# A change to a kernel

A Trainium2 kernel in raw Bass. Each change is traced through the code before it is run; then its result is given, and at the end why.

## The inputs

From the reference program:

~~~python
D_MODEL = 1024
BATCH = 1
SEQ = 1024
DEPTH = 1
DEC_BATCH = 8
DEC_SEQ = 1
PAST_LEN = 4096
PAGE_SIZE = 128
ATTN_WIDTH = D_MODEL // 2
POOL_WIDTH = D_MODEL - ATTN_WIDTH
N_HEADS = 8
HEAD_DIM = ATTN_WIDTH // N_HEADS
POOL_WINDOWS = (2, 4, 8, 16)
N_POOL_GROUPS = len(POOL_WINDOWS)
POOL_GROUP_DIM = POOL_WIDTH // N_POOL_GROUPS
POOL_STATE_LEN = max(POOL_WINDOWS) - 1
D_FF = -(-8 * D_MODEL // 768) * 256
IN_COLS = 3 * ATTN_WIDTH + N_HEADS + POOL_WIDTH
QBLOCK = 128
DEEPNORM_ALPHA = (2.0 * DEPTH) ** 0.25
DEEPNORM_BETA = (8.0 * DEPTH) ** -0.25
LN_EPS = 1e-5
NEG_INF = -1e30
kernel_name = "hymba_fox_poolformer_deepnorm_step"
~~~

The reference program's inputs, by name, type and shape:

~~~text
x_prompt: float32 [1, 1024, 1024]
x_sample: float32 [8, 1, 1024]
cache_k: float32 [1, 320, 128, 8, 64]
cache_v: float32 [1, 320, 128, 8, 64]
cache_logf: float32 [1, 320, 128, 8]
state_pool: float32 [1, 8, 15, 512]
page_table: int32 [8, 32]
w_in: float32 [1, 1024, 2056]
b_f: float32 [1, 8]
w_pool: float32 [1, 4, 128, 128]
pool_scale: float32 [1, 512]
w_o: float32 [1, 1024, 1024]
ln1_g: float32 [1, 1024]
ln1_b: float32 [1, 1024]
w_gate: float32 [1, 1024, 2816]
w_up: float32 [1, 1024, 2816]
w_down: float32 [1, 2816, 1024]
ln2_g: float32 [1, 1024]
ln2_b: float32 [1, 1024]
~~~

## The kernel

This version passes the check below. Parts that the changes do not touch are left out, as marked.

~~~python
from contextlib import ExitStack
import numpy as np
import concourse.bass as bass
from concourse import mybir
F32 = mybir.dt.float32
F32R = mybir.dt.float32r
I32 = mybir.dt.int32
U32 = mybir.dt.uint32
ALU = mybir.AluOpType
ACT = mybir.ActivationFunctionType
AX = mybir.AxisListType
P = 128
# ... lines 13 to 15 left out
RT = ROWS // P
NB = 8
H = 8
HD = 64
AW = H * HD
PAIRS = H // 2
STEPS = 2 * RT
GROUPS = 4
STATE = 15
NPAGE = 32
# ... lines 26 to 36 left out
SCALE = HD ** -0.5
# ... lines 38 to 51 left out
TILES = list(range(3 * PAIRS)) + [3 * PAIRS + g for g in reversed(range(GROUPS))]
CATORDER = (0, 1, 2, 7, 6, 5, 3, 4)
CATPRE = 4
# ... lines 55 to 62 stand in the diff
        steps = [(n, m, k) for n in positions for m in range(3) for k in range(KC)]
        at = 0
        for c in range(2 * STEPS):
            to = len(steps) * sum(share[:c + 1]) // sum(share)
            chunks[p, c] = steps[at:to]
            for n, m, k in steps[at:to]:
                last[n] = STEPS * p + c // 2
# ... lines 70 to 73 left out
MIXSLOT = {STEPS * (PAIRS - 1) + 8: 3, STEPS * (PAIRS - 1) + 11: 2, STEPS * (PAIRS - 1) + 14: 1}
PAIR = 2
NPAIR = FT // PAIR
def segments():
    order = [("G", 0)]
    for j in range(NPAIR):
        order += [("U", 2 * j), ("G", 2 * j + 1), ("U", 2 * j + 1)]
# ... lines 81 to 89 left out
END["G", 0] = BEGIN["U", 0] + KC // 2
# ... lines 91 to 117 left out
ESLOTS = [x for x in range(8, 48) if x % STEPS not in (0, 1, 11, 12, 13)]
# ... lines 119 to 143 left out
LNVEC2 = BEGIN["U", FT - 1] + 2
LAST = max(SAMPLE2 + 8, NORM2 + 2 * RT + 4)
def weight_order():
    order = [("G", 0, 0), ("U", 0, 0)]
    for j in range(NPAIR):
        f = 2 * j
        if j >= 1:
            order += [("U", f, END["U", f - 1])]
        order += [("G", f + 1, END["G", f]), ("D", f, END["D", j - 1] if j >= 1 else END["G", 0])]
        order += [("U", f + 1, END["U", f]), ("D", f + 1, END["U", f])]
        order += [("G", f + 2, END["G", f + 1])] if j + 1 < NPAIR else []
    return order
WORDER = weight_order()
WTILE = {(kind, f): e for e, (kind, f, _) in enumerate(WORDER)}
class Chain:
    def __init__(self, eng, sem):
        self.eng, self.sem, self.n = eng, sem, 0
# ... lines 161 to 166 left out
def build(nc, t):
    ctx = ExitStack()
    with ctx:
        def sb(name, shape, dt=F32):
            return ctx.enter_context(nc.sbuf_tensor(name, shape, dt))
        def sem(name):
            return ctx.enter_context(nc.semaphore(name))
# ... lines 174 to 176 left out
        WH = sb("WH", [P, WS, D], F32R)
        WL = sb("WL", [P, WS, D], F32R)
        R2 = sb("R2", [P, 6, D], F32R)
# ... lines 180 to 187 stand in the diff
        GB = sb("GB", [P, NPAGE, H])
        PDN = sb("PDN", [P, 2, 4, 32])
        PN = sb("PN", [P, H])
# ... lines 191 to 194 left out
        psc = sb("psc", [P, GROUPS])
# ... lines 196 to 222 left out
        XH, XL = (part[:].rearrange("p (k n) -> p k n", n=XS) for part in (XHS, XLS))
        YH, YL = (part[:, X1:].rearrange("p (k n) -> p k n", n=D) for part in (XHS, XLS))
# ... lines 225 to 232 left out
        def output_weights(m):
            if m in (2, OC):
                lo = [WH[:, 2, :], WL[:, 2, :]]
                hi = [R2[:, 4, :], R2[:, 5, :]]
            else:
                part = (WH, WL) if m in (0, 3) else (R2, R2)
                at = 2 * (m == 1)
                hi = [part[0][:, r, :] for r in range(2)]
                lo = [part[1][:, at + r, :] for r in range(2)]
            return [[x.rearrange("p (k n) -> p k n", n=HALF) for x in part] for part in (hi, lo)]
        def raw_weight(e):
            return (e + 2) % WS
        def weight_slot(kind, f):
            if kind == "D":
                return (WH[:, 2, :], WL[:, 2, :]) if f % 2 == 0 else (R2[:, 4, :], R2[:, 5, :])
# ... lines 248 to 251 left out
        TB = PSM[:, 4:6, :].rearrange("p a n -> p (a n)")
        OB = PSM[:, 6, :]
# ... lines 254 to 260 stand in the diff
        PD, PND = PDN[:, 0], PDN[:, 1]
        L = [AR[:, n * D:(n + 1) * D] for n in (0, 1)]
        PT = [AR[:, n * D:(n + 1) * D] for n in (2, 3)]
        NF = [AR[:, n * D:(n + 1) * D] for n in (4, 5)]
# ... lines 265 to 287 left out
        gb = GB[:].rearrange("p t h -> p (t h)")
# ... lines 289 to 316 left out
        CSP = GB[:].rearrange("p t h -> p (t h)").rearrange("p (k n) -> p k n", k=KC)
        hidp = SC[:].rearrange("p t h -> p (t h)").rearrange("p (a k n) -> p a k n", a=2, k=4)
        hsilu, gsum = PR[:, 0:4, :], PR[:, 4:12, :]
        def slots():
            return [(x, *divmod(x, STEPS)) for x in range(SLOTS + 2)]
        order, torder = ["F"], ["F", ("kn", 0)]
        for x, p, s in slots():
            order += [("s", x)] if x < SLOTS else []
# ... lines 325 to 327 left out
            torder += [("t", x - 1)] if 1 <= x <= SLOTS else []
            order += [("w", MIXSLOT[x])] if x in MIXSLOT else []
        U = numbered(order + [("w", 0)])
        T = numbered(torder + [("sn", 0), ("sn", 1), "un"] + [("x1", i) for i in range(RT)])
        O = numbered(["ft", "c", ("q", 0), ("pv", 0), ("q", 1)] + [("pv", n) for n in range(1, SLOTS // 2)] + ["sp", "sw"])
        def pair_rows(p):
            return AO if p in STAGED else ACC[:, p, :]
# ... lines 335 to 340 left out
        def raw_count(e):
            return 16 * sum(raw_slot(n) == raw_slot(e) for n in range(e + 1))
# ... lines 343 to 349 stand in the diff
            sem(n) for n in ("s_full", "s_free", "pt_full", "pt_free", "o_full", "o_free"))
        tb_full, tb_free = sem("tb_full"), sem("tb_free")
# ... lines 352 to 355 left out
        nf_ld = [sem("nf_ld0"), sem("nf_ld1")]
# ... lines 357 to 389 left out
        block = ctx.enter_context(nc.Block())
        @block.sync
        def _(sp):
# ... lines 393 to 410 left out
            def row_bias(p, hh):
                sp.dma_start(NF[hh], negF_d[2 * p + hh:2 * p + hh + 1, :].to_broadcast([P, ROWS])).then_inc(nf_ld[hh], 16)
            entry(0)
            for dst, src in ((wf_raw, t["wf"]), (xs_raw, t["xsT"])):
                sp.dma_start(dst, src).then_inc(xswf_ld, 16)
# ... lines 416 to 422 stand in the diff
                if p == 0:
                    sp.wait_ge(ent_lo, KC + WS + 1)
# ... lines 425 to 446 left out
            for hh in range(2):
                row_bias(0, hh)
# ... lines 449 to 455 stand in the diff
            query_weights(3)
            for x, p, s in slots():
                if x == 6:
                    sp.wait_ge(tb_full, T["g", 1] + 1)
# ... lines 460 to 471 left out
                if s == 8 and p + 1 < PAIRS:
                    sp.wait_ge(s_free, U["s", x - 1] + 1)
                    row_bias(p + 1, 0)
                if s == 0 and 1 <= p < PAIRS:
                    sp.wait_ge(s_free, U["s", x - 1] + 1)
# ... lines 477 to 499 left out
            def weight_tile(e):
                kind, f, _ = WORDER[e]
# ... lines 502 to 509 left out
            sp.wait_ge(s_free, U["s", SLOTS - 1] + 1)
# ... lines 511 to 526 left out
            sp.dma_start(GB[:].rearrange("p t h -> p (t h)"), G_d[0]).then_inc(gb_ld, 16)
# ... lines 528 to 547 left out
            sp.dma_start(GB[:].rearrange("p t h -> p (t h)"), G_d[1]).then_inc(gb_ld, 16)
# ... lines 549 to 560 left out
            for u in range(LAST):
                b, o = divmod(u, WIN)
# ... lines 563 to 603 left out
                if o == G_LOAD and b + 2 < NB:
                    sp.wait_ge(m_max, b + 2)
                    sp.dma_start(GB[:].rearrange("p t h -> p (t h)"), G_d[b + 2]).then_inc(gb_ld, 16)
# ... lines 607 to 628 left out
        @block.gpsimd
        def _(pool):
            link = Chain(pool, pool_chain)
            for tile, value in ((ones, 1.0), (PN, 0.0)):
                pool.memset(tile[:], value).then_inc(consts, 1)
            pool.memset(eps[:], EPS).then_inc(consts, 1)
# ... lines 635 to 649 left out
            def multiply(n):
                b, c = divmod(n, NKP)
# ... lines 652 to 663 left out
            def query_lo(p, hh):
                a, b = slice(64 * hh, 64 * hh + 64), slice(64 - 64 * hh, 128 - 64 * hh)
                pool.wait_ge(conv_hi, 6 * p + 3 * hh + 1)
                pool.tensor_tensor(R2[b, 3 * hh, :], QX[a, :], R2[a, 3 * hh, :].bitcast(F32), ALU.subtract
                                  ).then_inc(conv_lo, 1)
                pool.wait_ge(conv_lo, 6 * p + 3 * hh + 1)
            def key_lo(p, hh, n):
                a, b = slice(64 * hh, 64 * hh + 64), slice(64 - 64 * hh, 128 - 64 * hh)
                pool.wait_ge(conv_hi, 6 * p + 3 * hh + 2)
                pool.tensor_tensor(R2[(a, b)[n], 3 * hh + 2, :], KX[p % 2][a, :], R2[a, 3 * hh + 1, :].bitcast(F32),
                                  ALU.subtract).then_inc(conv_lo, 1)
                pool.wait_ge(conv_lo, 6 * p + 3 * hh + 2 + n)
            def entry_rest(n):
                e = KC + n
                pool.wait_ge(ent_hi, e + 1)
# ... lines 679 to 684 stand in the diff
                    for b in range(NB):
                        pool.dma_start(G_d[b], GT[:, b // 4, (b % 4) * NPAGE * H:(b % 4 + 1) * NPAGE * H]).then_inc(g_st, 16)
                if s in (0, 1) and 1 <= p < PAIRS or s in (11, 12, 13) and p + 1 < PAIRS:
# ... lines 688 to 698 left out
                for n in range(2 * WS, NWT):
                    if ENTRY[n] + 1 == x:
                        entry_rest(n)
# ... lines 702 to 707 stand in the diff
                pool.memset(AR[:, at - 8:at], 0.0).then_inc(pads, 1)
            pool.wait_ge(pads, 2)
            for g in reversed(range(GROUPS)):
# ... lines 711 to 722 left out
                if g + 1 < GROUPS:
                    pool.wait_ge(s_full, U["w", g + 1] + 1)
# ... lines 725 to 728 left out
                ins = pool.tensor_tensor(AR[:, at + 1:at + ROWS], u[:, 1:], u[:, 0:ROWS - 1], ALU.add)
                for n in range(1, g + 1):
                    link(ins)
                    src, dst = WIN_AT[(n + 1) % 2], WIN_AT[n % 2]
                    ins = pool.tensor_tensor(AR[:, dst:dst + ROWS], AR[:, src:src + ROWS],
                                             AR[:, src - 2 ** n:src + ROWS - 2 ** n], ALU.add)
# ... lines 735 to 742 left out
            def rest(e):
                kind, f, _ = WORDER[e]
# ... lines 745 to 748 left out
            for tile, value in ((PND, 0.0), (PD, 1.0)):
                pool.memset(tile, value).then_inc(consts, 1)
# ... lines 751 to 764 left out
            for i in range(RT - 1):
# ... lines 766 to 769 left out
                pool.tensor_tensor(ACC[:, i, cols], ACC[:, i, cols], LB2[:, cols], ALU.add).then_inc(n2_b, 1)
        @block.scalar
        def _(act):
            def entry_hi(e):
# ... lines 774 to 781 left out
                act.copy(dst, WR[:, raw_slot(e), :]).then_inc(ent_hi, 1)
            def keep(n, m):
# ... lines 784 to 786 left out
                elif 3 <= n < 3 * PAIRS:
# ... lines 788 to 790 left out
                    elif kind == 2:
                        act.wait_ge(tb_full, T["vn", p - 1] + 1)
                    elif p >= 2:
                        act.wait_ge(conv_lo, 6 * (p - 2) + 6)
                        act.wait_ge(tb_full, T["kn", p - 2] + 1)
                elif n >= 3 * PAIRS:
                    g = TILES[n] - 3 * PAIRS
                    if g == 0:
                        act.wait_ge(tb_full, T["kn", PAIRS - 1] + 1)
# ... lines 800 to 803 left out
                if m < 2:
                    act.copy(raw_product(n, m), third(n, m)).then_inc(pt_free, 1)
                else:
                    act.copy(SST[:, TILES[n], :], third(n, m)[:, LASTW:])
                    act.copy(raw_product(n, m), third(n, m)[:, 0:LASTW]).then_inc(pt_free, 1)
            def query_hi(p, hh):
                a = slice(64 * hh, 64 * hh + 64)
                act.wait_ge(pt_free, 9 * p + 3)
                if p >= 1:
                    act.wait_ge(s_full, U["s", STEPS * (p - 1) + RT * hh + RT - 1] + 1)
                act.copy(R2[a, 3 * hh, :], QX[a, :]).then_inc(conv_hi, 1)
            def key_hi(p, hh, n):
                a, b = slice(64 * hh, 64 * hh + 64), slice(64 - 64 * hh, 128 - 64 * hh)
                act.wait_ge(pt_free, 9 * p + 6)
                if p >= 1:
                    act.wait_ge(s_full, U["s", STEPS * (p - 1) + RT * hh + RT - 1] + 1)
                act.copy(R2[(a, b)[n], 3 * hh + 1, :], KX[p % 2][a, :]).then_inc(conv_hi, 1)
# ... lines 821 to 825 left out
            def key_rows(p):
                act.wait_ge(tb_full, T["kn", p] + 1)
                if p >= 1:
                    act.wait_ge(kn_st, 16 * p)
                act.copy(KN, TB).then_inc(tb_free, 1)
                store_rows("kn", p)
            def keep_pair(p):
# ... lines 833 to 837 left out
                act.copy(ACC[:, p, :], AO).then_inc(pair_kept, 1)
            def output_hi(m):
# ... lines 840 to 842 left out
                elif m < 3:
                    act.wait_ge(pt_full, 3 * NWT)
                    act.wait_ge(s_full, U["s", SLOTS - 1] + 1)
                else:
                    act.wait_ge(o_full, OUNIT[(0, 0) if m == 3 else (HRT, 1)] + 1)
                hi = (WH[:, 0:2, :], R2[:, 0:2, :], R2[:, 4:6, :], WH[:, 0:2, :], R2[:, 4:6, :])[m]
                act.copy(hi, WR[:, 0:2, :]).then_inc(wo_hi, 1)
            def cat_rows_hi(half, k):
# ... lines 851 to 855 left out
                else:
                    act.wait_ge(s_free, U["w", k - GROUPS] + 1)
                hc = slice(half * HALF, (half + 1) * HALF)
                act.copy(YH[:, k, hc], ACC[:, k, hc]).then_inc(cat_hi, 1)
            act.wait_ge(xswf_ld, 32)
            act.copy(XH[:, :, ROWS:XW], xs_raw.rearrange("p (k n) -> p k n", k=KC)).then_inc(small_hi, 1)
            act.copy(wfH[:].rearrange("p k n -> p (k n)"), wf_raw).then_inc(small_hi, 1)
            entry_hi(0)
            act.wait_ge(ent_hi, 2)
# ... lines 865 to 872 stand in the diff
            act.activation(fb, fa, ACT.Exp, scale=-1.0).then_inc(f_t, 1)
            query_hi(0, 0)
# ... lines 875 to 884 left out
            act.wait_ge(consts, 3)
            act.activation(sd[:, 0, 0:1], eps[:], ACT.Exp)
            for m in range(3):
# ... lines 888 to 900 stand in the diff
                                   ).then_inc(e_done, 1)
                if x == 0:
# ... lines 903 to 910 left out
                if x < SLOTS:
                    for n, m, k in CHUNKS[p, 2 * s]:
                        if k == KC - 1:
# ... lines 914 to 920 stand in the diff
                    act.copy(PT[1][:, 0:w], TB[:, 0:w]).then_inc(tb_free, 1)
                if x == SLOTS - 1:
                    scale_row(x)
                if x < SLOTS:
# ... lines 925 to 927 left out
                if x < SLOTS - 1:
# ... lines 929 to 941 left out
                if x == SLOTS - 3:
# ... lines 943 to 945 left out
                if x == SLOTS - 2:
# ... lines 947 to 954 left out
            def tile_hi(e):
                kind, f, _ = WORDER[e]
# ... lines 957 to 961 left out
                elif kind == "U" and f >= 1:
# ... lines 963 to 967 left out
                act.copy(weight_slot(kind, f)[0], WR[:, raw_weight(e), :]).then_inc(ffn_hi, 1)
# ... lines 969 to 971 left out
            def rows_hi(v):
                act.wait_ge(tb_full, T["x1", v] + 1)
                act.copy(YH[:, :, v * P:(v + 1) * P], TB.rearrange("p (k n) -> p k n", k=KC)).then_inc(x1_hi, 1)
# ... lines 975 to 994 left out
            def hidden_hi(f):
                if f == FT - 1:
                    for half, ready, count, done in ((0, gu_half, 1, hh_half), (1, gu_done, FT, hh_done)):
                        hc = slice(half * HALF, (half + 1) * HALF)
                        act.wait_ge(ready, count)
                        act.copy(R2[:, 2, hc], GU[:, hc]).then_inc(done, 1)
                    return
                act.wait_ge(gu_done, f + 1)
                act.copy(R2[:, 2 * (f % 2), :], GU).then_inc(hh_done, 1)
# ... lines 1004 to 1007 left out
            def factors():
                act.wait_ge(ln2_ld, 32)
                act.wait_ge(silu_done, FT)
                act.copy(GB2, LG2).then_inc(n2_f, 1)
                act.wait_ge(e_var, 2)
                act.copy(BB2, LB2).then_inc(n2_lb, 1)
            def normalize(i):
                if i < RT:
                    act.wait_ge(n2_mean, i + 1)
                    if i == 0:
                        act.wait_ge(hl_done, FT)
                        act.wait_ge(consts, 5)
# ... lines 1020 to 1030 left out
            def sample_partials(g):
# ... lines 1032 to 1037 left out
                act.copy(gu_s[:, 0:n], PSM[:, 7, 0:n]).then_inc(e_gs, 1)
# ... lines 1039 to 1051 left out
            for u in range(LAST):
                b, o = divmod(u, WIN)
# ... lines 1054 to 1063 left out
                for f in range(FT):
                    if END["U", f] + 1 == u:
# ... lines 1066 to 1083 left out
        @block.tensor
        def _(pe):
            def claim(u):
                if u >= 1:
                    pe.wait_ge(s_free, u)
# ... lines 1089 to 1113 left out
            def turn(src, n=RT):
                for i in range(n):
                    ins = pe.transpose(TB[:, i * P:(i + 1) * P], src(i), ident[:])
                return ins
            pe.wait_ge(consts, 1)
            for _ in range(WARM):
# ... lines 1120 to 1122 left out
            for k in range(KC):
# ... lines 1124 to 1129 left out
                for at, (a, b) in enumerate(((0, 0), (1, 0), (0, 1))):
# ... lines 1131 to 1133 left out
                    for m in range(3):
                        ins = pe.matmul(fbank[m], w[a][:, k, :], x[b][:, k, columns(m)],
                                        start=(k == 0 and at == 0), stop=(k == KC - 1 and at == 2))
                        if k == KC - 1 and at == 2 and m >= 1:
                            ins.then_inc((s_full, tb_full)[m - 1], 1)
# ... lines 1139 to 1141 left out
            pe.wait_ge(small_ld, 16 * 7)
# ... lines 1143 to 1145 left out
            for i in range(RT):
                pe.transpose(ob[:, i * H:(i + 1) * H], fz[:, i * P:(i + 1) * P], ident[0:H, 0:H])
            pe.transpose(ob[0:NB, RT * H:(RT + 1) * H], fz[:, ROWS:FRW], ident[0:H, 0:H]).then_inc(ob_full, 1)
# ... lines 1149 to 1181 stand in the diff
                pe.wait_ge(d_done, GROUPS - g)
                ps, at = claim(U["w", g]), window(g)
                pe.wait_ge(mix_ld, 16 * 3)
                for half in range(2):
                    hc = slice(half * HALF, (half + 1) * HALF)
                    ins = pe.matmul(ps[:, hc], WP[:, g, :], AR[:, at + half * HALF:at + (half + 1) * HALF],
# ... lines 1188 to 1214 left out
            for x, p, s in slots():
                if x < SLOTS:
# ... lines 1217 to 1225 left out
                if x in (4, 5):
                    pe.wait_ge(ob_free, O["c"] + 1)
                    claim_tb(T["g", x - 4])
                    turn(lambda h: LS[:, x - 4, h * P:(h + 1) * P]).then_inc(tb_full, 1)
                if s == 1 and p < PAIRS:
                    claim_tb(T["vn", p])
                    pe.wait_ge(pt_free, 9 * p + 9)
                    turn(lambda i: VST[:, i * P:(i + 1) * P]).then_inc(tb_full, 1)
                if s == 11 and p + 1 < PAIRS:
                    claim_tb(T["kn", p + 1])
                    pe.wait_ge(pt_free, 9 * p + 15)
                    turn(lambda i: KX[(p + 1) % 2][:, i * P:(i + 1) * P]).then_inc(tb_full, 1)
                if x < SLOTS:
                    for n, m, k in CHUNKS[p, 2 * s]:
                        product_step(n, m, k)
                if x >= 3 and x % 2:
                    weighted_values(x - 3)
                v = x - 1
# ... lines 1244 to 1250 stand in the diff
                    for n, m, k in CHUNKS[p, 2 * s + 1]:
                        product_step(n, m, k)
                if x >= SLOTS:
                    output_ahead(x - SLOTS + 2)
            def turn_sample(m):
                pe.wait_ge(pt_free, 3 * NWT)
                claim_tb(T["sn", m])
                for j in range(8):
                    ins = pe.transpose(TB[0:NB, j * P:(j + 1) * P], SST[:, 8 * m + j, :], ident[:])
                ins.then_inc(tb_full, 1)
            def sample_states():
# ... lines 1262 to 1268 left out
                for g in range(GROUPS):
                    ins = pe.transpose(TB[0:STATE, g * P:(g + 1) * P], UT[:, g, 0:STATE], ident[:])
                ins.then_inc(tb_full, 1)
# ... lines 1272 to 1280 left out
            def rows_turn(v):
                claim_tb(T["x1", v])
                pe.wait_ge(n1_b, v + 1)
                turn(lambda k: ACC[:, v, k * P:(k + 1) * P]).then_inc(tb_full, 1)
            def maximum(b):
                pe.wait_ge(m_max, b + 1)
                pe.transpose(PSM[0:H, 6, 0:P], mxp[:], ident[:]).then_inc(m_t, 1)
            for n, (m, i) in enumerate(OSTEPS):
                unit = OUNIT[i, OHALF[m]]
                if n not in (0, 2, 3):
                    pe.wait_ge(wo_lo, m + 1)
                    if first_step(m, i):
                        if unit == 1:
                            pe.wait_ge(s_free, len(U))
# ... lines 1295 to 1312 left out
                if n == 26:
                    pe.wait_ge(consts, 4)
                    claim_ob(O["sw"] + 1)
                    for q in range(AW // P):
                        ins = pe.matmul(PSM[:, 6, q * P:(q + 1) * P], PND[:].rearrange("p a n -> p (a n)"), ident[:],
# ... lines 1318 to 1320 left out
            def first_unit(u):
                half, n = divmod(u, KC)
# ... lines 1323 to 1356 left out
            def down_part(j, n, r):
                i, half = n // 2, n % 2
                w = weight_slot("D", 2 * j + r)
                for m, (a, b) in enumerate(PARTS):
                    ins = pe.matmul(PSM[:, 2 + n % 4, :], R2[:, 2 * r + a, i * P:(i + 1) * P],
# ... lines 1362 to 1407 left out
            def to_columns(b):
                pe.wait_ge(am_done, b + 1)
                pe.wait_ge(own_done, b + 1)
                for c in range(AW // P):
                    pe.transpose(PSM[:, 7, 126 * c:126 * c + P], AM[:, c * P:(c + 1) * P], ident[:])
                for a in range(2):
                    ins = pe.matmul(PSM[a * HD:(a + 1) * HD, 7, HALF - 4:], VSD[:, b * HD:(b + 1) * HD], ident[0:H, a:H:2],
                                    start=True, stop=True, skip_group_check=True)
                ins.then_inc(am_full, 1)
            def decode(u):
                b, o = divmod(u, WIN)
# ... lines 1419 to 1464 left out
            def sample_sum(g):
                pe.wait_ge(e_gs, g + 1)
                for i in range(min(4, FT - 4 * g)):
                    ins = pe.transpose(PSM[:, 7, i * P:(i + 1) * P], gu_s[:, i * P:(i + 1) * P], ident[:])
                ins.then_inc(e_sum, 1)
            def sample(u):
# ... lines 1471 to 1475 left out
                if u == TURN1:
                    pe.wait_ge(e_x1, 1)
                    for k in range(KC):
                        ins = pe.transpose(PSM[:, 7, k * NB:(k + 1) * NB], xs1[:, k * P:(k + 1) * P], ident[0:NB, 0:NB])
# ... lines 1480 to 1497 left out
        @block.vector
        def _(dve):
            link = Chain(dve, dve_chain)
            def entry_lo(e):
# ... lines 1502 to 1505 left out
                else:
                    hi, lo = (part[:, max(0, e - 1), 0:ROWS] for part in (XH, XL))
                dve.tensor_tensor(lo, WR[:, raw_slot(e), :], hi.bitcast(F32), ALU.subtract).then_inc(ent_lo, 1)
            def first_query_lo(hh):
                a, b = slice(64 * hh, 64 * hh + 64), slice(64 - 64 * hh, 128 - 64 * hh)
                dve.wait_ge(conv_hi, 3 * hh + 1)
                dve.tensor_tensor(R2[b, 3 * hh, :], QX[a, :], R2[a, 3 * hh, :].bitcast(F32), ALU.subtract
                                  ).then_inc(conv_lo, 1)
            def first_key_lo(hh, n):
                a, b = slice(64 * hh, 64 * hh + 64), slice(64 - 64 * hh, 128 - 64 * hh)
                dve.wait_ge(conv_hi, 3 * hh + 2)
                dve.tensor_tensor(R2[(a, b)[n], 3 * hh + 2, :], KX[0][a, :], R2[a, 3 * hh + 1, :].bitcast(F32),
                                  ALU.subtract).then_inc(conv_lo, 1)
            def reduce_keys(n):
                b, c = divmod(n, NKP)
# ... lines 1521 to 1531 left out
                dve.tensor_reduce(out[:, c * KP:(c + 1) * KP, :].rearrange("p j h -> p (j h)"),
                                  keys.rearrange("p (a n) -> p a n", n=HD), AX.X, ALU.add).then_inc(k_red, 1)
# ... lines 1534 to 1542 left out
            def mixer_output(g):
                dve.wait_ge(s_full, U["w", g] + 1)
                dve.wait_ge(u_tail, GROUPS - g)
                dve.tensor_scalar(ACC[:, GROUPS + g, :], S, psc[:, g:g + 1], None, ALU.mult).then_inc(s_free, 1)
# ... lines 1547 to 1559 left out
            def keep_sample(m):
                dve.wait_ge(tb_full, T["sn", m] + 1)
# ... lines 1562 to 1572 left out
            dve.wait_ge(small_ld, 16 * 7)
            link(dve.memset(fone, 1.0))
            dve.wait_ge(s_full, U["F"] + 1)
            dve.wait_ge(tb_full, T["F"] + 1)
            for m, bank in enumerate((0, 1, 4)):
                ins = dve.tensor_scalar(fz[:, columns(m)], PSM[0:H, bank, 0:columns(m).stop - columns(m).start], bfc[:], None, ALU.add)
                ins.then_inc(tb_free if m == 2 else s_free if m == 1 else dve_chain, 1)
            link.n += 1
            dve.wait_ge(dve_chain, link.n)
            dve.wait_ge(s_free, 1)
# ... lines 1583 to 1585 left out
            dve.tensor_scalar(fnf, fb, 1.0, None, ALU.add).then_inc(f_u, 1)
            first_query_lo(0)
            dve.wait_ge(f_l, 1)
            link(dve.tensor_scalar(fnf, fnf, -1.0, None, ALU.add))
            link(dve.tensor_tensor(fnf, fb, fnf, ALU.subtract))
            link(dve.tensor_tensor(fa, fa, fnf, ALU.add))
# ... lines 1592 to 1606 left out
            def suffix_scan(m):
                dve.wait_ge(logf_ld, 32)
                dve.wait_ge(mask_done, 1)
                link(dve.tensor_tensor_scan(LS[:, m, :], scanmask, LF[:, m, :], 0.0, ALU.mult, ALU.add))
                dve.tensor_copy(suftot[:, m, :], LS[:, m, :].rearrange("p (h k) -> p h k", h=H)[:, :, P - 1]
                                ).then_inc(suf_scan, 1)
            def invert_sum(x):
                dve.wait_ge(e_done, x + 1)
# ... lines 1615 to 1625 stand in the diff
                                             ALU.add, ALU.min, negm[:, x % 2:x % 2 + 1]).then_inc(s_free, 1)
                if x == 0:
                    suffix_scan(0)
                if x < WS - 1 and x != 1:
                    entry_lo(KC + WS + x + 1)
                for n in range(EARLY):
                    if ERED[n] == x and EMUL.index(EMUL[n]) == n:
                        reduce_keys(n)
                if x in (3, 5):
# ... lines 1635 to 1638 left out
                    for q in (32, 64):
                        link(dve.tensor_tensor(query, query, OB[q:q + NB, 0:2 * P], ALU.add))
                    dve.tensor_tensor(query, query, OB[96:96 + NB, 0:2 * P], ALU.add).then_inc(ob_free, 1)
# ... lines 1642 to 1649 left out
                if x in (4, 5):
                    m = x - 4
                    dve.wait_ge(tb_full, T["g", m] + 1)
                    dve.tensor_copy(GT[:, m, :].rearrange("p (r h) -> p r h", h=H),
                                    TB.rearrange("p (h r) -> p r h", h=H)).then_inc(tb_free, 1)
                if s == 1 and p < PAIRS:
                    dve.wait_ge(tb_full, T["vn", p] + 1)
# ... lines 1657 to 1660 left out
                    entry_lo(KC + WS + x + 1)
                if x == SLOTS - 1:
                    invert_sum(x)
# ... lines 1664 to 1670 stand in the diff
                        dve.tensor_copy(PT[0][:, 0:w], TB[:, 0:w]).then_inc(tb_free, 1)
                if x < SLOTS - 1:
                    invert_sum(x)
# ... lines 1674 to 1676 left out
                if x in MIXSLOT:
                    mixer_output(MIXSLOT[x])
# ... lines 1679 to 1685 stand in the diff
                            dve.wait_ge(g_st, 16 * NB)
                        elif q == 2:
                            dve.wait_ge(pair_kept, 1)
# ... lines 1689 to 1695 stand in the diff
                    suffix_scan(1)
                if x + 1 in MIXSLOT:
                    mixer_input(MIXSLOT[x + 1])
                if x == SLOTS - 2:
                    output_lo(0)
                if x == SLOTS:
                    for r in range(CATPRE, AHEAD):
                        cat_rows_lo(0, r)
            def output(i, half):
# ... lines 1705 to 1707 left out
                dve.scalar_tensor_tensor(out=ACC[:, i, cols], in0=(XR if i < HRT else ACC)[:, i, cols], scalar=ALPHA,
                                         in1=output_bank(n), op0=ALU.mult, op1=ALU.add).then_inc(o_free, 1)
            def statistics(i, rows, src, done):
# ... lines 1711 to 1714 left out
                dve.tensor_scalar(sd[0:rows, i, 1:2], mv[0:rows, i, 1:2], EPS, None, ALU.add).then_inc(done, 1)
# ... lines 1716 to 1721 left out
            def row_scale(i):
                link(dve.bn_aggr(mv[:, i, :], st[:].rearrange("p a n -> p (a n)")))
                dve.tensor_scalar(sd[:, i, 1:2], mv[:, i, 1:2], EPS, None, ALU.add).then_inc(n1_var, 1)
# ... lines 1725 to 1728 left out
            def row_shift(i):
# ... lines 1730 to 1732 left out
                dve.scalar_tensor_tensor(out=ACC[:, i, :], in0=ACC[:, i, :], scalar=rs[:, i, 0:1], in1=LB,
                                         op0=ALU.mult, op1=ALU.add).then_inc(n1_b, 1)
# ... lines 1735 to 1739 left out
            def row_maximum(b):
# ... lines 1741 to 1746 left out
                link(dve.scalar_tensor_tensor(out=score, in0=score, scalar=SCALE, in1=GB[:], op0=ALU.mult, op1=ALU.add))
# ... lines 1748 to 1750 left out
            def head_maximum(b):
                dve.wait_ge(m_t, b + 1)
                link(dve.tensor_reduce(gm[:], PSM[0:H, 6, 0:P], AX.X, ALU.max))
                dve.tensor_scalar(dg[:], ident[0:H, 0:H], gm[:], None, ALU.mult).then_inc(m_dg, 1)
            us = SST[:, 3 * PAIRS:, :]
            def sample_columns():
                dve.wait_ge(ob_full, O["sw"] + 1)
                for g in range(GROUPS):
                    ins = dve.tensor_scalar(CS[:, GROUPS + g, :], OB[:, g * NB:(g + 1) * NB], psc[:, g:g + 1], None,
                                            ALU.mult)
                ins.then_inc(ob_free, 1)
            def sample_inputs():
# ... lines 1763 to 1765 left out
                link(dve.tensor_reduce(snew[:], PROD.rearrange("b (h n) -> b h n", h=H), AX.X, ALU.add))
                link(dve.scalar_tensor_tensor(out=snew[:], in0=snew[:], scalar=SCALE, in1=f_new[:],
                                              op0=ALU.mult, op1=ALU.subtract))
                dve.tensor_tensor(LNEW, LNEW, snew[:].rearrange("b (o h) -> b o h", o=1).to_broadcast([NB, NB, H]),
                                  ALU.add).then_inc(lnew_done, 1)
            def sample_state():
                dve.wait_ge(ob_full, O["sp"] + 1)
                dve.tensor_tensor(SS, OB[:, 0:GROUPS * NB].rearrange("p (g b) -> p g b", g=GROUPS), us, ALU.add
# ... lines 1774 to 1779 left out
                dve.wait_ge(tb_full, T["un"] + 1)
# ... lines 1781 to 1843 left out
            def sum_probabilities(b):
                dve.wait_ge(m_exp, b * 2 + 2)
                link(dve.tensor_reduce(psum_row[:], PR[:].rearrange("p t h -> p h t"), AX.X, ALU.add))
# ... lines 1847 to 1849 left out
            def invert_denominator(b):
# ... lines 1851 to 1855 left out
                own = VSD[:, b * HD:(b + 1) * HD]
# ... lines 1857 to 1861 left out
            def keep_columns(b):
# ... lines 1863 to 1865 left out
                for a in range(2):
                    half = slice(a * HD, (a + 1) * HD)
                    ins = dve.tensor_reduce(column[half], heads[half, :, :, a], AX.X, ALU.add)
                link(ins)
                dve.tensor_tensor(column, column, PSM[:, 7, HALF - 4:], ALU.add).then_inc(am_cs, 1)
# ... lines 1871 to 1879 left out
            def hidden_lo(f):
                if f == FT - 1:
                    for half, ready, count, done in ((0, hh_half, 1, hl_half), (1, hh_done, FT, hl_done)):
                        hc = slice(half * HALF, (half + 1) * HALF)
                        dve.wait_ge(ready, count)
                        dve.tensor_tensor(R2[:, 3, hc], GU[:, hc], R2[:, 2, hc].bitcast(F32), ALU.subtract).then_inc(done, 1)
                    return
                dve.wait_ge(hh_done, f + 1)
                dve.tensor_tensor(R2[:, 2 * (f % 2) + 1, :], GU, R2[:, 2 * (f % 2), :].bitcast(F32), ALU.subtract
                                  ).then_inc(hl_done, 1)
            def add_down(j, n):
# ... lines 1891 to 1895 left out
                dve.tensor_tensor(cols, cols, PSM[:, 2 + n % 4, :], ALU.add).then_inc(d_free, 1)
            def decode(u):
                b, o = divmod(u, WIN)
# ... lines 1899 to 1917 left out
            def row_sum(i):
# ... lines 1919 to 1921 left out
                dve.tensor_tensor_reduce(ACC[:, i, :], ACC[:, i, :], PSM[:, bank:bank + 2, :].rearrange("p a n -> p (a n)"),
                                         1.0, 0.0, ALU.add, ALU.add, mv[:, i, 0:1]).then_inc(d_free, 2)
                dve.wait_ge(d_free, n + 2)
                dve.tensor_scalar(mv[:, i, 1:2], mv[:, i, 0:1], -1.0 / D, None, ALU.mult).then_inc(n2_mean, 1)
            def last_row_factors():
                dve.wait_ge(t_used, len(STREAM))
                dve.wait_ge(n2_mean, RT)
                dve.scalar_tensor_tensor(out=LASTROW, in0=ACC[:, RT - 1, :], scalar=mv[:, RT - 1, 1:2], in1=GB2,
                                         op0=ALU.add, op1=ALU.mult).then_inc(n2_g, 1)
                dve.wait_ge(n2_sd, RT)
                dve.reciprocal(rs[:, RT - 1, 0:1], sd[:, RT - 1, 0:1]).then_inc(n2_rs, 1)
            def row_factors(v):
# ... lines 1934 to 1938 left out
                dve.scalar_tensor_tensor(out=ACC[:, v, :], in0=ACC[:, v, :], scalar=mv[:, v, 1:2], in1=GB2,
                                         op0=ALU.add, op1=ALU.mult).then_inc(n2_g, 1)
            def normalize(s):
# ... lines 1942 to 1945 left out
                if s == RT:
# ... lines 1947 to 1950 left out
                    for half in range(2):
                        hc = slice(half * HALF, (half + 1) * HALF)
                        dve.scalar_tensor_tensor(out=LASTROW[:, hc], in0=LASTROW[:, hc], scalar=rs[:, RT - 1, 0:1],
                                                 in1=BB2[:, hc], op0=ALU.mult, op1=ALU.add).then_inc(n2_last, 1)
                    dve.wait_ge(n2_y, RT - 1)
                    dve.tensor_tensor(ACC[:, RT - 2, HALF:], ACC[:, RT - 2, HALF:], BB2[:, HALF:], ALU.add).then_inc(n2_last, 1)
            dve.wait_ge(misc_st, 16 * 4)
            dve.memset(rden[:], 0.0)
            def sample_mean(n, done):
                for q in range(4):
                    m, half = q // 2, q % 2
                    cols = slice(half * HALF, (half + 1) * HALF)
                    ins = dve.scalar_tensor_tensor(out=xs2[:, cols], in0=(xs2 if m else xs1)[:, cols],
                                                   scalar=1.0 if m else ALPHA, in1=PSM[32 * q:32 * q + NB, 6, :],
                                                   op0=ALU.mult, op1=ALU.add)
# ... lines 1966 to 1969 left out
            def sample_scale(n):
# ... lines 1971 to 1973 left out
                link(dve.tensor_scalar(xs2, xs2, rs[0:NB, RT, 0:1], rs[0:NB, RT, 1:2], ALU.mult, ALU.add))
            def sample_factors(done):
                dve.tensor_tensor(xs2, xs2, svec, ALU.mult).then_inc(done, 1)
            def sample_offsets(out, vector, done):
                dve.tensor_tensor(out, xs2, vector, ALU.add).then_inc(done, 1)
            def sample_add(g):
# ... lines 1980 to 1983 left out
                dve.tensor_reduce(gsum[:, 0:2 * tiles, :], PSM[:, 7, 0:tiles * P].rearrange("p (a q b) -> p a b q", q=2, b=32
                                  )[:, :, 0:NB, :], AX.X, ALU.add).then_inc(e_add, 1)
# ... lines 1986 to 1992 left out
            for u in range(LAST):
                if u > 2 and u - 1 in TURN_U:
                    rows_lo(TURN_U[u - 1])
                for f in range(FT):
                    if END["U", f] == u:
                        gate_times_up(f)
                    if END["U", f] + 1 == u:
# ... lines 2000 to 2048 left out
def kernel(x_prompt, x_sample, cache_k, cache_v, cache_logf, state_pool, page_table, w_in, b_f, w_pool, pool_scale,
# ... lines 2050 to 2092 left out
    ins = {
        "xT": chunked(x.T), "xsT": chunked(xs.T).reshape(P, -1), "x": x, "xs": xs,
        "w_in": tiles(pair_order, P), "wf": chunked(wf).reshape(P, -1), "bf": arr["b_f"].reshape(H, 1),
        "w_pool": arr["w_pool"][0].transpose(1, 0, 2), "pscale": arr["pool_scale"].reshape(GROUPS, P).T,
# ... lines 2097 to 2123 left out
~~~

## The check

Each version is built for the chip and then run in the instruction-level simulator with its race detector on. The run must end, and the outputs must be finite and agree with the reference within bounds. A version can fail by a data race, a semaphore race, a deadlock, NaN or inf, wrong values, a read of memory that it has not written, or a refusal by the build. The simulator fills memory that was never written with NaN and refuses most reads of bytes that still belong to an earlier tile. The race detector takes semaphore waits and drains, with what follows from them, as order. Queue order serves between TensorE's matmuls and transposes, except in the row-tile case below; on another engine it does not order a compute instruction's write after an earlier compute instruction's read, whatever the distance. It also counts as data races, when nothing orders them, two engines on one PSUM bank and 32-partition quadrant, reads included; two matmuls from different row tiles of one tiling mode into one bank and quadrant; and two Pool instructions in which different Q7 cores both read or both write the same 16 partitions, the cores being counted from each operand's start partition. A wait on an engine's compute instruction covers its earlier compute instructions. Most reads of SBUF or PSUM bytes last written under another tensor's name are refused, padding included.

## Change 1, to the kernel above

~~~diff
--- before.py
+++ after.py
@@ -55,8 +55,10 @@
 AHEAD = 6
 SLOTS = PAIRS * STEPS
 STAGED = (0, 2)
+def row_tile(s):
+    return RT - 1 - s % RT
 def product_steps():
-    share = [RT + 4 - s % RT for s in range(STEPS) for _ in range(2)]
+    share = [RT + 3 - row_tile(s) for s in range(STEPS) for _ in range(2)]
     chunks, last = {}, {}
     for p in range(PAIRS):
         positions = range(3 * p + 3, 3 * p + 6) if p + 1 < PAIRS else range(3 * PAIRS, NWT)
@@ -180,8 +182,7 @@
         ACC = sb("ACC", [P, RT, D])
         AR = sb("AR", [P, 10 * D + 16])
         ident = sb("ident_sb", [P, P])
-        identR = sb("identR", [P, P], F32R)
-        causalR = sb("causalR", [P, P], F32R)
+        causal = sb("causal_sb", [P, P])
         QB = sb("QB", [P, AW])
         SC = sb("SC", [P, NPAGE, H])
         PR = sb("PR", [P, NPAGE, H])
@@ -254,7 +255,6 @@
         B7 = PSM[:, 7, :]
         page = PG[32:33, :].bitcast(I32)
         LNEW = PG[0:NB, 0:NB * H].rearrange("b (c h) -> b c h", h=H)
-        causal = GB[:].rearrange("p t h -> p (t h)")[:, 0:P]
         sc = SC[:].rearrange("p t h -> p (t h)")
         xs_raw, wf_raw = sc[:, 2 * KC * NB:3 * KC * NB], sc[:, 3 * KC * NB:]
         f_rows = sc[:, 3 * KC * NB:].rearrange("p (i h) -> p i h", h=H)
@@ -343,7 +343,7 @@
         def x_entered(k):
             return 1 if k == 0 else k + 2
         xswf_ld, small_ld, raw_ld = sem("xswf_ld"), sem("small_ld"), [sem(f"raw_ld{n}") for n in range(WS)]
-        consts, cons_hi = sem("consts"), sem("cons_hi")
+        consts, masked = sem("consts"), sem("masked")
         small_hi, small_lo = sem("small_hi"), sem("small_lo")
         ent_hi, ent_lo = sem("ent_hi"), sem("ent_lo")
         s_full, s_free, pt_full, pt_free, o_full, o_free = (
@@ -416,7 +416,7 @@
             entry(1)
             entry(2)
             for dst, src in ((bfc[:], t["bf"]), (cum, t["cum"]),
-                             (ident[:], t["ident"]), (causal, t["causal"]), (psc[:], t["pscale"]),
+                             (ident[:], t["ident"]), (causal[:], t["causal"]), (psc[:], t["pscale"]),
                              (page, t["page"]), (LNEW, t["newmask"])):
                 sp.dma_start(dst, src).then_inc(small_ld, 16)
             def query_weights(p):
@@ -449,7 +449,6 @@
             query_weights(0)
             entry(KC + 2 * WS)
             query_weights(1)
-            sp.wait_ge(cons_hi, 2)
             for dst, src in ((RC, t["rcnt"]), (SEL, t["sel"])):
                 sp.dma_start(dst, src).then_inc(mix_ld, 16)
             query_weights(2)
@@ -679,6 +678,16 @@
                 pool.wait_ge(ent_lo, e)
                 hi, lo = WH[:, tile_slot(n), :], WL[:, tile_slot(n), :]
                 pool.tensor_tensor(lo, WR[:, raw_slot(e), :], hi.bitcast(F32), ALU.subtract).then_inc(ent_lo, 1)
+            def mask_block(x):
+                p, s = divmod(x, STEPS)
+                hh, i = s // RT, row_tile(s)
+                if s % RT == 0:
+                    pool.wait_ge(nf_ld[hh], 16 * (p + 1))
+                block = NF[hh][:, i * P:(i + 1) * P]
+                pool.tensor_tensor(block, block, causal[:], ALU.add).then_inc(masked, 1)
+                pool.wait_ge(masked, x + 1)
+            pool.wait_ge(small_ld, 16 * 7)
+            mask_block(0)
             for x, p, s in slots():
                 if x == 6:
                     pool.wait_ge(tb_free, T["g", 1] + 1)
@@ -702,6 +711,9 @@
                 for n in range(EARLY):
                     if EMUL[n] == x:
                         multiply(n)
+                if x + 1 < SLOTS:
+                    pool.wait_ge(s_free, U["s", x] + 1)
+                    mask_block(x + 1)
             pool.wait_ge(kn_st, 16 * PAIRS)
             pool.wait_ge(tb_free, T["vn", PAIRS - 1] + 1)
             for at in WIN_AT:
@@ -865,8 +877,6 @@
             for e in range(2, KC + WS):
                 entry_hi(e)
             act.wait_ge(small_ld, 16 * 7)
-            act.copy(identR[:], ident[:]).then_inc(cons_hi, 1)
-            act.copy(causalR[:], causal).then_inc(cons_hi, 1)
             for m in range(3):
                 keep(0, m)
             act.wait_ge(f_z, 1)
@@ -888,13 +898,13 @@
                 keep(2, m)
             key_rows(0)
             def scale_row(x):
-                w = (x % RT + 1) * P
+                w = (row_tile(x) + 1) * P
                 act.wait_ge(inv_done, x + 1)
                 act.activation(L[x % 2][:, 0:w], L[x % 2][:, 0:w], ACT.Copy, scale=rinv[:, x % 2:x % 2 + 1]
                                ).then_inc(l_done, 1)
             for x, p, s in slots():
                 if x < SLOTS:
-                    w = (x % RT + 1) * P
+                    w = (row_tile(x) + 1) * P
                     act.wait_ge(s_free, U["s", x] + 1)
                     act.activation(L[x % 2][:, 0:w], L[x % 2][:, 0:w], ACT.Exp, scale=-1.0,
                                    bias=negm[:, x % 2:x % 2 + 1], accum_out=rsum[:, x % 2:x % 2 + 1]
@@ -914,7 +924,7 @@
                             keep(n, m)
                 v = x - 1
                 if 0 <= v < SLOTS and v % 2:
-                    w = (v % RT + 1) * P
+                    w = (row_tile(v) + 1) * P
                     act.wait_ge(tb_full, T["t", v] + 1)
                     if v >= 2:
                         act.wait_ge(ob_full, O["pv", (v - 2) // 2] + 1)
@@ -1149,33 +1159,28 @@
             claim_tb(T["kn", 0])
             pe.wait_ge(pt_free, 6)
             turn(lambda i: KX[0][:, i * P:(i + 1) * P]).then_inc(tb_full, 1)
-            pe.wait_ge(cons_hi, 2)
             def scores(x, p, s):
-                hh, i = s // RT, s % RT
-                if i == 0:
+                hh, i = s // RT, row_tile(s)
+                if s % RT == 0:
                     pe.wait_ge(conv_hi, 6 * p + 3 * hh + 3)
                     pe.wait_ge(conv_lo, 6 * p + 3 * hh + 3)
                 ps, w = claim(U["s", x]), (i + 1) * P
                 for c in range(0, w, HALF):
                     n = min(HALF, w - c)
-                    diag = c + n == w
                     for part in (1, 2):
                         ins = pe.matmul(ps[:, c:c + n], R2[:, 3 * hh, i * P:(i + 1) * P],
-                                        R2[:, 3 * hh + part, c:c + n], start=(part == 1),
-                                        stop=(part == 2 and not diag))
-                    if diag:
-                        ins = pe.matmul(ps[:, w - P:w], identR[:], causalR[:], start=False, stop=True)
+                                        R2[:, 3 * hh + part, c:c + n], start=(part == 1), stop=(part == 2))
                 ins.then_inc(s_full, 1)
             def weighted_values(v):
                 p, s = divmod(v, STEPS)
-                hh, i = s // RT, s % RT
+                hh, i = s // RT, row_tile(s)
                 ob = claim_ob(O["pv", v // 2])
                 pe.wait_ge(tb_free, T["t", v + 1] + 1)
                 pe.wait_ge(tb_free, T["vn", p] + 1)
-                for kt in range(i + 2):
-                    for a in range(max(0, kt - i), 2):
+                for kt in range(i + 1):
+                    for a in range(2 if kt < i else 1):
                         ins = pe.matmul(ob[HD * a:HD * a + HD, 0:P], VN[p % 2][:, kt * P + hh * HD:kt * P + hh * HD + HD],
-                                        PT[a][:, kt * P:(kt + 1) * P], start=(kt == 0), stop=(kt == i + a),
+                                        PT[a][:, kt * P:(kt + 1) * P], start=(kt == 0), stop=(kt == i - a),
                                         skip_group_check=True)
                 ins.then_inc(ob_full, 1)
             def mixer(g):
@@ -1244,7 +1249,7 @@
                 if 0 <= v < SLOTS:
                     claim_tb(T["t", v])
                     pe.wait_ge(l_done, v + 1)
-                    turn(lambda i: L[v % 2][:, i * P:(i + 1) * P], n=v % RT + 1).then_inc(tb_full, 1)
+                    turn(lambda i: L[v % 2][:, i * P:(i + 1) * P], n=row_tile(v) + 1).then_inc(tb_full, 1)
                 if x in MIXSLOT:
                     mixer(MIXSLOT[x])
                 if x < SLOTS:
@@ -1615,11 +1620,10 @@
                 dve.reciprocal(rinv[:, x % 2:x % 2 + 1], rsum[:, x % 2:x % 2 + 1]).then_inc(inv_done, 1)
             for x, p, s in slots():
                 if x < SLOTS:
-                    hh, i = s // RT, s % RT
+                    hh, i = s // RT, row_tile(s)
                     w = (i + 1) * P
                     dve.wait_ge(s_full, U["s", x] + 1)
-                    if i == 0:
-                        dve.wait_ge(nf_ld[hh], 16 * (p + 1))
+                    dve.wait_ge(masked, x + 1)
                     if x >= 2:
                         dve.wait_ge(tb_full, T["t", x - 2] + 1)
                     dve.tensor_tensor_reduce(L[x % 2][:, 0:w], S[:, 0:w], NF[hh][:, 0:w], -SCALE, 3e38,
@@ -1664,7 +1668,7 @@
                 v = x - 1
                 if 0 <= v < SLOTS:
                     if v % 2 == 0:
-                        w = (v % RT + 1) * P
+                        w = (row_tile(v) + 1) * P
                         dve.wait_ge(tb_full, T["t", v] + 1)
                         if v >= 2:
                             dve.wait_ge(ob_full, O["pv", (v - 2) // 2] + 1)
@@ -1679,7 +1683,7 @@
                 v = x - 3
                 if v >= 0 and v % 2 == 0:
                     q, r = divmod(v, STEPS)
-                    hh, i = r // RT, r % RT
+                    hh, i = r // RT, row_tile(r)
                     dve.wait_ge(ob_full, O["pv", v // 2] + 1)
                     if r == 0:
                         if q == 1:
@@ -1689,7 +1693,7 @@
                         elif q == 3:
                             dve.wait_ge(k_red, EARLY)
                     for a in range(2):
-                        ins = dve.tensor_copy(pair_rows(q)[hh * HD:(hh + 1) * HD, (i + a) * P:(i + a + 1) * P],
+                        ins = dve.tensor_copy(pair_rows(q)[hh * HD:(hh + 1) * HD, (i - a) * P:(i - a + 1) * P],
                                               OB[a * HD:(a + 1) * HD, 0:P])
                     ins.then_inc(ob_free, 1)
                 if x == 1:
~~~

### Trace

1. The diff, hunk by hunk.
 - `row_tile(s)` is new, and `share` in `product_steps` becomes `RT + 3 - row_tile(s)`. This alters CHUNKS and `last`.
 - SBUF: `identR` and `causalR` (F32R) go. `causal_sb` [128,128] F32 comes in, and the view `causal` of GB goes.
 - Semaphore `cons_hi` is replaced by `masked`.
 - sync: the causal DMA targets the new tensor, and the wait on `cons_hi` before RC/SEL is removed.
 - Pool: `mask_block` adds `causal` into a block of NF[hh]. It runs once before the loop and then at the end of each slot.
 - scalar: two copies are removed; widths follow `row_tile`.
 - tensor: `scores` drops the identity matmul; `weighted_values` uses rows i and i-1; the transpose count follows `row_tile`.
 - vector: `i` follows `row_tile`, the wait on `nf_ld` becomes one on `masked`, and the destination becomes `i - a`.

2. Space and first writers. Two tensors of 512 bytes per partition go and one comes, so SBUF shrinks by 512 bytes per partition. `causal_sb` is written by the DMA counted in `small_ld`. Pool runs `pool.wait_ge(small_ld, 16 * 7)` before `mask_block(0)`, and seven DMAs add 16 each, so the read follows the write. Pool's operands are SBUF only, which the Trainium skill's PSUM page requires of GpSimd.

3. Is the mask the same number? Formerly ident.T @ causal added causal[p, q] to S on the last 128 columns. Now block i of NF receives causal[p, q], and the reduce forms S + NF times -SCALE. The sum is the same in the same orientation. Row tile i reads columns 0 to (i+1)·128, so its last block is block i.

4. Does an earlier masked block spoil a later row? With RT = 8, s = 0 gives i = 7, s = 1 gives 6, s = 7 gives 0. Tile 6 reads blocks 0..6, of which only block 6 is masked; block 7 is not read. Before block 6 is masked, tile 7 must have read it unmasked: `pool.wait_ge(s_free, U["s", x] + 1)` precedes `mask_block(x + 1)`, and `s_free` is raised by the vector reduce itself. Closed.

5. Reload of NF. For hh = 0, p = 0, sync waits at s = 8 for `s_free` of slot 7. That reduce waited `masked` >= 8, which follows all eight Pool writes. Pool then waits `nf_ld[0]` >= 32 at slot 16. The vector engine gets the DMA order through `masked`. For hh = 1 the wait is on slot 15 and works alike. Closed by `pool.wait_ge(nf_ld[hh], 16 * (p + 1))`.

6. `weighted_values`, v = 0: i = 7, kt = 0..7, `a` runs over 0, 1 for kt < 7 and over 0 for kt = 7. PT[0] holds tile 7 (stop at kt = 7) and PT[1] tile 6 (stop at kt = 6). v = 6: i = 1, kt = 0 with both, kt = 1 with a = 0 only. The copy goes to tile columns i and i-1. Every column is written once. Closed.

7. The removed wait on `cons_hi` in the tensor stream guarded `identR`/`causalR`, which are gone; `ident` itself is covered by the tensor engine's own wait on `small_ld`. In the sync stream it stood before RC and SEL, whose placement is in lines left out, so nothing is concluded there.

8. Pool is now in the loop of the vector engine: slot x+1's reduce waits for Pool's iteration x to finish. At x = 6 Pool waits for `tb_free` of ("g", 1), which the vector engine raises in slot 5. That closes. The waits inside `multiply` are left out, so it is not judged.

9. Now the altered shares. `row_tile(s)` = 7 - s % 8, so each of a slot's two chunks has share 11 - 7 + s % 8 = 4 + s % 8. Over s = 0..7 that is 4..11, sum 60, twice 120. For 32 chunks the total is 240. For p + 1 < PAIRS there are three positions, three m and KC = 8, so 72 steps, ordered (n, m, k). The first position is steps 0..23, the second (the key tile) 24..47, the third 48..71.

10. Who consumes these at a fixed slot? The tensor stream has
 `if s == 11 and p + 1 < PAIRS:` … `pe.wait_ge(pt_free, 9 * p + 15)`,
 and only after it `for n, m, k in CHUNKS[p, 2 * s]: product_step(n, m, k)`. For p = 0 the wait needs 15. `keep` raises `pt_free` once per (n, m), so tiles 0..2 give 9, and 15 needs all three thirds of tiles 3 and 4. This count agrees with the passing waits of 3, 6 and 9p + 9.
 Is step 47 issued before s = 11?

11. Cumulative share before slot 11: 120 after s = 7, +8 = 128, +10 = 138, +12 = 150. `to` = 72·150 // 240 = 45. Steps 0..44 have been issued. Steps 45, 46 and 47 are tile 4, m = 2, k = 5, 6, 7, and they are missing. Slot 11's first chunk brings 157, `to` = 47; its second brings 164, `to` = 49. Step 47 is therefore in CHUNKS[0, 23], issued in slot 11 after the wait.

12. The old count as a control: shares 12 - s % 8, sum 68·2 = 136 per half, total 272. Before slot 11: 136 + 24 + 22 + 20 = 202, `to` = 72·202 // 272 = 53, at least 48. The old wait could be met; the new one cannot.

13. Could anything else bring `pt_free` to 15? In the printed lines it is raised by `act.copy(raw_product(n, m), ...)`, one per third, and the third (4, 2) cannot be complete without k = 5..7. The scalar stream calls `keep` for it only at `k == KC - 1` of that chunk. The tensor queue is in order: its own wait stands ahead of the matmuls that would satisfy it. The skill's page on TensorE allows only LDWEIGHTS to be pulled ahead, and matmuls stay in program order. So it stops at x = 11 on every schedule.

14. The other fixed slots: at s = 1 of the next pair the wait is 9p + 9, after all 72 steps of the pair before, so it can be met. The first position finishes in slot 6 (78 + 10 = 88 of the 80 needed), before s = 11.

15. Ranking. The mask, the reversed rows and the reload all close. The wait of the tensor engine for `pt_free` 15 at slot 11 of pair 0 depends on its own matmuls queued behind it; it is certain, and no earlier fault was found on printed lines. The forecast is that the run stops with the tensor engine waiting for ever.

Verdict before the run: it deadlocks (chance of passing: 4 in 100).

### Result

The version deadlocked.

~~~text
DeadlockException: Deadlock detected!
simulate(): machine quiescent with 34 timeline(s) still parked — deadlock:
  core 0 I-10673: parked on SemWait { wait: SyncWait { sync_type: semaphore, id: 114, ant_name: Some("pt_free"), wait_mode: sem_ge_imm, wait_value: Some(15), wait_reg: None }, receive_overhead_ns: 29 }
  core 0 I-17473: parked on SemWait { wait: SyncWait { sync_type: semaphore, id: 117, ant_name: Some("tb_full"), wait_mode: sem_ge_imm, wait_value: Some(17), wait_reg: None }, receive_overhead_ns: 11 }
  core 0 I-340: parked on SemWait { wait: SyncWait { sync_type: semaphore, id: 110, ant_name: Some("ent_lo"), wait_mode: sem_ge_
~~~

## Trying a fix

Steps 10 to 13 found it: `pt_free` 15 is the wait in slot 11, and the new `share` set it off; the message is cut. The same slip in Pool: slots 57 to 63 are masked before the window sums that slot 56's `mixer` likely awaits. Both orders need mending.

~~~diff
--- before.py
+++ after.py
@@ -59,5 +59,5 @@
     return RT - 1 - s % RT
 def product_steps():
-    share = [RT + 3 - row_tile(s) for s in range(STEPS) for _ in range(2)]
+    share = [RT + 4 - s % RT for s in range(STEPS) for _ in range(2)]
     chunks, last = {}, {}
     for p in range(PAIRS):
@@ -712,5 +712,5 @@
                     if EMUL[n] == x:
                         multiply(n)
-                if x + 1 < SLOTS:
+                if x + 1 <= min(MIXSLOT):
                     pool.wait_ge(s_free, U["s", x] + 1)
                     mask_block(x + 1)
@@ -720,5 +720,11 @@
                 pool.memset(AR[:, at - 8:at], 0.0).then_inc(pads, 1)
             pool.wait_ge(pads, 2)
+            ready = min(MIXSLOT) + 1
             for g in reversed(range(GROUPS)):
+                upto = max([y for y in MIXSLOT if MIXSLOT[y] == g], default=SLOTS - 1)
+                for y in range(ready, upto + 1):
+                    pool.wait_ge(s_free, U["s", y - 1] + 1)
+                    mask_block(y)
+                ready = upto + 1
                 n = NWT - 1 - g
                 if g == 0:
~~~

The old shares issue 53 steps before slot 11, so 48 are in. Pool masks up to slot 56 in its loop, then 57 to 59, 60 to 62 and 63 ahead of groups 2, 1 and 0; each mask needs only window sums already made. All 64 blocks keep their order. Space is unchanged. The risk is a left-out wait of Pool on work of a later slot, which the new per-slot link would close into a ring. A pass is likelier than not. Chance of passing: 70 in 100.

The patched version passed the check.

The run confirms that the patched version ends and passes in the simulator; it was not run on a chip. By the count of step 12, the first hunk cures the reported deadlock, and it gives up only the new `share`. Pool still masks all 64 blocks. The ring over the window sums rests on left-out lines, as who raises `d_done` is not printed; no run tested any hunk alone. Another candidate is a later `turn` of `KX`, with `T` renumbered and the scalar engine's `key_rows` moved later with it.

## Why change 1 failed

One engine's stream runs in order, so a wait cannot be met by work queued behind it. The Trainium skill's TensorE page keeps matmuls in program order and pulls ahead only LDWEIGHTS, so a chip would hang too. Before the change, the front-loaded shares protected these lines: the key tile's steps were issued before the slot that waits for them.

The trace in hindsight. The forecast was right. Steps 9 to 13 decided it; the message names the semaphore and value, though not the engine (the scalar engine's `key_hi` for pair 1 waits for the same count). Step 7 left RC and SEL open, and step 8 left `multiply` open, because both rest on left-out lines. Step 8 also did not follow Pool past its slot loop, where the window sums stand, so step 15's word that the mask closes was not shown for slots 57 to 63. The failing run stops too early to test the later slots. In the patched version the sync change and the Pool masks of all four pairs remain, the last seven placed among the window sums, and that run passed.

To carry over. When the shares that spread matmul steps over slots are changed, recount the cumulative steps at each slot where the same engine waits for those products: the last step a wait needs, directly or through another engine, must be issued before that wait in the engine's own stream.
